# A change to a kernel

A Trainium2 kernel in Tile for eight cores. Each change is traced through the code before it is run; then its result is given, and at the end why.

## The inputs

From the reference program:

~~~python
D_MODEL = 1024
BATCH = 1
SEQ = 512
DEPTH = 1
MLA_HEADS = 8
MLA_NOPE_DIM = 64
MLA_ROPE_DIM = 32
MLA_V_DIM = 64
MLA_Q_RANK = 256
MLA_KV_RANK = 128
MOBA_HEADS = 8
MOBA_HEAD_DIM = 64
MOBA_BLOCK = 256
MOBA_TOPK = 3
MOBA_Q_CHUNK = 32
D_FF = 4 * D_MODEL
ROPE_THETA = 10000.0
NORM_EPS = 1e-6
Q_BLOCK = 128
NEG_INF = -1e30
MLA_WIDTH = MLA_HEADS * MLA_V_DIM
MOBA_WIDTH = MOBA_HEADS * MOBA_HEAD_DIM
MIX_WIDTH = MLA_WIDTH + MOBA_WIDTH
IN_COLS = MLA_Q_RANK + MLA_KV_RANK + MLA_ROPE_DIM + 3 * MOBA_WIDTH
kernel_name = 'hymba_mla_moba_sandwich_layer'
_drawn_inputs = setup_float32
def setup_float32(seed: int = 0) -> dict:
    key = jax.random.key(0)
    ks = jax.random.split(key, 14)
    def nrm(k, shape, scale):
        return jax.random.normal(k, shape, jnp.float32) * scale
    def gain(k, n):
        return 1.0 + 0.05 * jax.random.normal(k, (DEPTH, n), jnp.float32)
    return {
        'x': nrm(ks[0], (BATCH, SEQ, D_MODEL), 1.0),
        'attn_pre_g': gain(ks[1], D_MODEL),
        'w_in': nrm(ks[2], (DEPTH, D_MODEL, IN_COLS), D_MODEL ** -0.5),
        'mla_q_norm_g': gain(ks[3], MLA_Q_RANK),
        'w_mla_q_up': nrm(ks[4], (DEPTH, MLA_Q_RANK, MLA_HEADS * (MLA_NOPE_DIM + MLA_ROPE_DIM)), MLA_Q_RANK ** -0.5),
        'mla_kv_norm_g': gain(ks[5], MLA_KV_RANK),
        'w_mla_kv_up': nrm(ks[6], (DEPTH, MLA_KV_RANK, MLA_HEADS * (MLA_NOPE_DIM + MLA_V_DIM)), MLA_KV_RANK ** -0.5),
        'w_out': nrm(ks[7], (DEPTH, MIX_WIDTH, D_MODEL), MIX_WIDTH ** -0.5),
        'attn_post_g': gain(ks[8], D_MODEL),
        'mlp_pre_g': gain(ks[9], D_MODEL),
        'w_up': nrm(ks[10], (DEPTH, D_MODEL, D_FF), D_MODEL ** -0.5),
        'w_down': nrm(ks[11], (DEPTH, D_FF, D_MODEL), D_FF ** -0.5),
        'mlp_post_g': gain(ks[12], D_MODEL),
    }
def setup_float32(seed=0):
    import zlib
    import numpy as np
    out = dict(_drawn_inputs(seed))
    spreads = {}
    factors = {}
    for name, (base, spread) in spreads.items():
        noise = np.random.default_rng([zlib.crc32(name.encode()), seed]).standard_normal(out[name].shape)
        drawn = base * np.exp(spread * noise) if base else spread * noise
        out[name] = __import__('jax').numpy.asarray(drawn.astype(out[name].dtype))
    for name, factor in factors.items():
        out[name] = (out[name] * factor).astype(out[name].dtype)
    return out
def setup_inputs():
    return {k: jnp.asarray(v).astype(jnp.bfloat16) for k, v in setup_float32(0).items()}
~~~

## The kernel

This version passes the check below.

~~~python
import math
import ml_dtypes
import numpy as np
import concourse.bass as bass
from concourse import mybir
BF = mybir.dt.bfloat16
F32 = mybir.dt.float32
ACT = mybir.ActivationFunctionType
ALU = mybir.AluOpType
AX = mybir.AxisListType
GROUPS = [list(range(8))]
EPS = 1e-6
S, D = 512, 1024
def input_shard_spec():
    eight = ("core_a", "core_b", "hbm")
    return {
        "x": (None, eight, None),
        "w_mla_q_up": (None, None, eight),
        "w_mla_kv_up": (None, None, eight),
        "w_up": (None, None, eight),
        "w_down": (None, eight, None),
    }
def _tables():
    bf = ml_dtypes.bfloat16
    pos = np.arange(S, dtype=np.float32)
    def angles(half):
        inv = (1.0 / (np.float32(10000.0) ** (np.arange(half, dtype=np.float32) / np.float32(half)))).astype(np.float32)
        return pos[:, None] * inv[None, :]
    a64 = angles(32)
    a32 = angles(16)
    cs = np.concatenate([np.cos(a64).T, np.sin(a64).T], axis=1)
    tabm = np.concatenate([np.cos(a32)[:, np.arange(32) % 16].T, np.sin(a32)[:, np.arange(32) % 16].T], axis=0)
    tabm = tabm.reshape(64, 8, 2, 32).transpose(0, 2, 1, 3).reshape(64, 512).astype(bf)
    sel = np.zeros((128, 64), np.float32)
    for k in range(128):
        for e in range(2):
            sel[k, 32 * e + 16 * e + k % 16] = 1.0
    pa = np.arange(128)
    pair = ((pa[:, None] % 32 == pa[None, :] % 32) / 1024.0).astype(np.float32)
    tabs = np.concatenate([sel, pair], axis=1).astype(bf)
    kr = np.zeros((8, 64, 64), np.float32)
    for r in range(8):
        for t in range(64):
            tok = 64 * r + t
            c, s = np.cos(a32[tok]), np.sin(a32[tok])
            kr[r, t] = np.concatenate([c, c, -s, s])
    return cs.astype(bf), tabs, tabm, kr
def kernel(tc, ins, outs):
    nc = tc.nc
    PE, DVE, SC, GP, SP = nc.tensor, nc.vector, nc.scalar, nc.gpsimd, nc.sync
    ET = mybir.EngineType
    out = outs[0][0]
    names = ("cs", "tabs", "tabm", "kr")
    cs_d, tabs_d, tabm_d, kr_d = (
        nc.inline_tensor(a, name="t_" + n) for n, a in zip(names, _tables())
    )
    def low():
        return nc.allow_low_precision(reason="sums of 256 squares, accumulated in fp32, rounded once as matmul operands")
    def after(inst, earlier):
        tc.add_manual_dep(
            inst.ins,
            earlier.ins.name,
            mybir.DependencyInfo(mybir.DependencyClass.Sync, mybir.DependencyReason.DATA),
            reason="keep the DMA engines free for the exchange",
        )
    with tc.sbuf_pool(name="sb", bufs=1) as sb, tc.psum_pool(name="ps", bufs=7) as ps, tc.psum_pool(
        name="pw", bufs=1
    ) as pw:
        def T(name, shape, dt=BF):
            return sb.tile(shape, dt, name=name)
        def bank(dt=F32):
            return ps.tile([128, 1024 if dt == BF else 512], dt, name="bank", tag="bank")
        uTo = T("uTo", [128, 8, 64])
        uTg = [T(f"uTg{i}", [128, 4, 512]) for i in range(2)]
        cTo = T("cTo", [128, 4, 64])
        cTg = [T("cTg0", [128, 8, 2, 64]), T("cTg1", [128, 512])]
        kT = [T(f"kT{h}", [128, 512]) for h in range(2)]
        mixT = [T(f"mixT{e}", [128, 8, 32]) for e in range(2)]
        mixR = [T(f"mixR{e}", [128, 8, 32]) for e in range(2)]
        u2To = T("u2To", [128, 2, 2, 4, 32])
        u2Tg = [T(f"u2Tg{i}", [128, 8, (2, 2, 4, 4, 4)[i], 32]) for i in range(5)]
        yP = [T(f"yP{i}", [128, 1024]) for i in range(4)]
        yR = [T(f"yR{i}", [128, 1024]) for i in range(4)]
        oB = [T(f"oB{i}", [128, 256]) for i in range(3)]
        oG = [T(f"oG{i}", [(32, 16, 16)[i], 8, 1024]) for i in range(3)]
        shared = [uTg[0], uTg[1], *cTg, kT[0], *mixR, *u2Tg, *yR, *oG]
        wt = T("wt", [128, 512])
        def spare(dt=F32):
            return pw.tile([128, 1024 if dt == BF else 512], dt, name="spare", tag="spare")
        def warm(n, cols=512):
            wps = spare()
            for _ in range(n):
                PE.matmul(wps[:, 0:cols], wt[:, 0:128], wt[:, 0:cols], start=True, stop=True)
        with (
            tc.collective(replica_groups=GROUPS, shared_outs=[t[:] for t in shared], sems=30) as cc,
            tc.manual_schedule(engines={ET.PE, ET.SP, ET.Pool}),
        ):
            sems = iter(cc.sems)
            def exchange(dst, src, **pattern):
                sem = next(sems)
                inc = cc.remote_dma_broadcast_einops(dst, src, remote_sem=sem, **pattern)
                trigger = cc.last_trigger
                cc.wait_inc(sem, inc, acquire=[dst])
                return trigger
            DVE.memset(wt[:], 0.0)
            xn = T("xn", [64, 1024])
            SP.dma_start(out=xn[:], in_=ins["x"][0])
            w_in = ins["w_in"][0].rearrange("(k p) c -> p k c", p=128)
            wlat = T("wlat", [128, 8, 416])
            SC.dma_start(out=wlat[:, 0:4], in_=w_in[:, 0:4, 0:416])
            g8 = T("g8", [8, 128])
            SP.dma_start(out=g8[:], in_=ins["attn_pre_g"][0].rearrange("(k p) -> k p", p=128))
            SP.dma_start(out=wlat[:, 4:8], in_=w_in[:, 4:8, 0:416])
            SC.preload_act_table_set("natural_log_exp_and_others")
            ones = T("ones", [128, 128])
            DVE.memset(ones[:], 1.0)
            zeros = T("zeros", [128, 256])
            DVE.memset(zeros[:], 0.0)
            def select(dst, src, pattern, base, step, op, fill):
                GP.affine_select(
                    out=dst, in_=src, pattern=pattern, compare_op=op, fill=fill, base=base, channel_multiplier=step
                )
            ident_t = T("ident", [128, 128])
            ident = ident_t[:]
            select(ident, ones[:], [[-1, 128]], 0, 1, ALU.is_equal, 0.0)
            pid_gp = GP.partition_id()
            krt = T("krt", [64, 64], F32)
            GP.dma_start(out=krt[:], in_=kr_d[bass.ds(pid_gp, 1), :, :])
            rot_t = T("rot", [128, 128])
            rotm = rot_t[:]
            rot4 = rotm.rearrange("p (b h i) -> p b h i", b=2, h=2)
            zero4 = zeros[:, 0:128].rearrange("p (b h i) -> p b h i", b=2, h=2)
            select(rot4[:, :, 0], zero4[:, :, 0], [[-64, 2], [-1, 32]], -32, 1, ALU.not_equal, -1.0)
            select(rot4[:, :, 1], zero4[:, :, 1], [[-64, 2], [-1, 32]], 0, 1, ALU.not_equal, 1.0)
            pid = SP.partition_id()
            gl = T("gl", [4, 128])
            DVE.memset(gl[:], 1.0)
            cs = T("cs", [32, 1024])
            SP.dma_start(out=cs[:], in_=cs_d[:, :])
            wqk = T("wqk", [128, 8, 128])
            wv = T("wv", [128, 8, 64])
            SP.dma_start(out=wqk[:, :, 0:64], in_=w_in[:, :, bass.ds(pid * 64 + 416, 64)])
            SP.dma_start(out=wqk[:, :, 64:128], in_=w_in[:, :, bass.ds(pid * 64 + 928, 64)])
            SP.dma_start(out=gl[0:2, :], in_=ins["mla_q_norm_g"][0].rearrange("(k p) -> k p", p=128))
            SP.dma_start(out=gl[2:3, :], in_=ins["mla_kv_norm_g"][0].rearrange("(k p) -> k p", p=128))
            epst = T("epst", [128, 1], F32)
            DVE.memset(epst[:], EPS)
            lat = T("lat", [64, 512])
            DVE.memset(lat[:, 384:448], 0.0)
            qT = [T(f"qT{h}", [128, 512]) for h in range(2)]
            va = [T(f"va{h}", [128, 4, 65]) for h in range(2)]
            scale = [96.0**-0.5, 64.0**-0.5]
            junk = T("junk", [128, 512], F32)
            junk2 = T("junk2", [64, 512], F32)
            four = T("four", [32, 128])
            DVE.tensor_copy(
                four[:].rearrange("p (r c) -> p r c", r=4), ident[0:32, 0:32].unsqueeze(1).broadcast_to([32, 4, 32])
            )
            warm(8)
            def rsq(name, ms, lo=0, hi=128, power=-0.5, bias=None):
                ln = sb.tile([128, 1], F32, name=f"ln_{name}")
                SC.activation(ln[lo:hi], ms, ACT.Ln, bias=epst[lo:hi] if bias is None else bias)
                r = sb.tile([128, 1], F32, name=f"r_{name}")
                SC.activation(r[lo:hi], ln[lo:hi], ACT.Exp, scale=power)
                return r
            with tc.high_priority():
                ss0 = T("ss0", [64, 3], F32)
                SC.activation(junk[0:64, :], xn[:, 0:512], ACT.Square, scale=1.0 / 32.0, accum_out=ss0[:, 0:1])
                DVE.scalar_tensor_tensor(
                    junk2[:], xn[:, 512:1024], 1.0 / 1024.0, xn[:, 512:1024], ALU.mult, ALU.mult, accum_out=ss0[:, 1:2]
                )
                DVE.tensor_scalar(ss0[:, 2:3], ss0[:, 1:2], EPS, None, ALU.add)
                r0 = rsq("0", ss0[:, 0:1], 0, 64, bias=ss0[:, 2:3])
                diag = T("diag", [64, 64])
                DVE.tensor_scalar(diag[:], ident[0:64, 0:64], r0[0:64], None, ALU.mult)
            gps0 = bank(BF)
            PE.transpose(gps0[:, 0:8], g8[:], ident[0:8, 0:8])
            gT0 = T("gT0", [128, 8], F32)
            DVE.tensor_copy(gT0[:], gps0[:, 0:8])
            for i in range(2):
                tp = bank()
                for k in range(4):
                    PE.matmul(
                        tp[:, 64 * k : 64 * k + 64], xn[:, 512 * i + 128 * k : 512 * i + 128 * k + 128], diag[:], start=True, stop=True
                    )
                sent_u = DVE.tensor_tensor(
                    uTo[:, 4 * i : 4 * i + 4],
                    tp[:, 0:256].rearrange("p (k t) -> p k t", k=4),
                    gT0[:, 4 * i : 4 * i + 4].unsqueeze(2).broadcast_to([128, 4, 64]),
                    ALU.mult,
                )
                exchange(
                    uTg[i][:].rearrange("p k (r t) -> p k r t", r=8), uTo[:, 4 * i : 4 * i + 4], repeat="R p k t -> S p k R t"
                )
            mask = [T(f"mask{e}", [128, 256]) for e in range(2)]
            def make_mask(e):
                for r in range(4):
                    p = slice(32 * r, 32 * r + 32)
                    select(mask[e][p, :], zeros[p, :], [[-1, 256]], 64 * r + 32 * e, 1, ALU.is_ge, -1e30)
            make_mask(0)
            GP.memset(kT[1][64:65, :], 0.0)
            GP.memset(qT[1][64:65, :], 0.0)
            for h in range(2):
                GP.memset(va[h][:, :, 64:65], 1.0)
            wqu = T("wqu", [128, 2, 128])
            first = SP.dma_start(out=wqu[:, :, 0:96], in_=ins["w_mla_q_up"][0].rearrange("(k p) c -> p k c", p=128))
            after(first, sent_u)
            wkvu = T("wkvu", [128, 128])
            SP.dma_start(out=wkvu[:], in_=ins["w_mla_kv_up"][0])
            tabs = T("tabs", [128, 192])
            SP.dma_start(out=wv[:, 0:3], in_=w_in[:, 0:3, bass.ds(pid * 64 + 1440, 64)])
            sel = [tabs[:, 0:32], tabs[:, 32:64]]
            pair = tabs[:, 64:192]
            lps, lps2 = bank(), bank()
            for i in range(2):
                for k in range(4 * i, 4 * i + 4):
                    PE.matmul(lps[0:64, 0:256], uTo[:, k, :], wlat[:, k, 0:256], start=k == 0, stop=k == 7)
                for k in range(4 * i, 4 * i + 4):
                    PE.matmul(lps2[0:64, 0:160], uTo[:, k, :], wlat[:, k, 256:416], start=k == 0, stop=k == 7)
            cps = [bank(), bank()]
            for i in range(2):
                PE.matmul(
                    cps[i][:],
                    four[:],
                    cs[:, 512 * i : 512 * i + 512],
                    start=True,
                    stop=True,
                )
            ssl = T("ssl", [64, 2], F32)
            lnl = T("lnl", [64, 2], F32)
            rl = T("rl", [64, 2], F32)
            krr = T("krr", [64, 64], F32)
            cosq, sinq = T("cosq", [128, 512]), T("sinq", [128, 512])
            with tc.high_priority():
                SC.activation(junk[0:64, 0:256], lps[0:64, 0:256], ACT.Square, scale=1.0 / 16.0, accum_out=ssl[:, 0:1])
                SC.activation(
                    junk[0:64, 256:384], lps2[0:64, 0:128], ACT.Square, scale=128.0**-0.5, accum_out=ssl[:, 1:2]
                )
                SC.activation(lnl[:], ssl[:], ACT.Ln, bias=epst[0:64])
                SC.activation(rl[:], lnl[:], ACT.Exp, scale=-0.5)
                DVE.tensor_tensor(krr[:, 0:32], lps2[0:64, 128:160], krt[:, 0:32], ALU.mult)
                DVE.tensor_tensor(krr[:, 32:48], lps2[0:64, 144:160], krt[:, 32:48], ALU.mult)
                DVE.tensor_tensor(krr[:, 48:64], lps2[0:64, 128:144], krt[:, 48:64], ALU.mult)
                DVE.tensor_tensor(lat[:, 448:480], krr[:, 0:32], krr[:, 32:64], ALU.add)
                DVE.tensor_copy(lat[:, 480:512], lat[:, 448:480])
                DVE.tensor_scalar(lat[:, 0:256], lps[0:64, 0:256], rl[:, 0:1], None, ALU.mult)
                scaled = SC.activation(lat[:, 256:384], lps2[0:64, 0:128], ACT.Copy, scale=rl[:, 1:2])
            after(SC.activation(cosq[:], cps[0][:], ACT.Copy), scaled)
            after(SC.activation(sinq[:], cps[1][:], ACT.Copy), scaled)
            qps = bank()
            def project_qk(lo, hi):
                for k in range(lo, hi):
                    PE.matmul(qps[:], wqk[:, k, :], uTg[k // 4][:, k % 4, :], start=k == 0, stop=k == 7)
            project_qk(0, 1)
            gps1 = bank(BF)
            PE.transpose(gps1[:, 0:4], gl[:], ident[0:4, 0:4])
            gTl = T("gTl", [128, 4], F32)
            DVE.tensor_copy(gTl[:], gps1[:, 0:4])
            ltp = bank(BF)
            for j in range(4):
                PE.transpose(ltp[:, 64 * j : 64 * j + 64], lat[:, 128 * j : 128 * j + 128], ident[0:64, 0:64])
            for js in ((0, 1), (2, 3)):
                with tc.high_priority():
                    sent_c = DVE.tensor_tensor(
                        cTo[:, js[0] : js[1] + 1],
                        ltp[:, 64 * js[0] : 64 * js[1] + 64].rearrange("p (j t) -> p j t", j=2),
                        gTl[:, js[0] : js[1] + 1].unsqueeze(2).broadcast_to([128, 2, 64]),
                        ALU.mult,
                    )
            exchange(cTg[0][:], cTo[:, 0:2], repeat="R p k t -> S p R k t")
            exchange(cTg[1][:].rearrange("p (r t) -> p r t", r=8), cTo[:, 2], repeat="R p t -> S p R t")
            exchange(kT[0][64:128, :].rearrange("p (r t) -> p r t", r=8), cTo[64:128, 3], repeat="R p t -> S p R t")
            project_qk(1, 8)
            qraw = T("qraw", [128, 512])
            t1 = T("t1", [128, 512])
            t2 = T("t2", [128, 512])
            tabm = T("tabm", [128, 512])
            after(SP.dma_start(out=tabm[64:128, :], in_=tabm_d[:, :]), sent_c)
            SP.dma_start(out=wv[:, 3:8], in_=w_in[:, 3:8, bass.ds(pid * 64 + 1440, 64)])
            SP.dma_start(out=tabs[:], in_=tabs_d[:, :])
            g_rows = T("g_rows", [128, 768])
            wo = T("wo", [128, 8, 1024])
            xo = T("xo", [128, 2, 256])
            wo_d = ins["w_out"][0].rearrange("(t r p) d -> t p r d", t=2, p=64)
            def load_wo(i):
                for t in range(2):
                    SP.dma_start(out=wo[64 * t : 64 * t + 64, 4 * i : 4 * i + 4], in_=wo_d[t, :, 4 * i : 4 * i + 4])
            def load_gain(i, name):
                SP.dma_start(
                    out=g_rows[:, 256 * i : 256 * i + 256],
                    in_=ins[name][0].rearrange("(c f) -> c f", c=4).unsqueeze(1).broadcast_to([4, 32, 256]),
                )
            load_wo(0)
            load_gain(0, "attn_post_g")
            load_gain(1, "mlp_pre_g")
            load_wo(1)
            for c in range(4):
                SP.dma_start(
                    out=xo[32 * c : 32 * c + 32], in_=ins["x"][0].rearrange("(e t) (c f) -> c t e f", e=2, c=4)[c]
                )
            wup = T("wup", [128, 8, 512])
            wdn = T("wdn", [128, 4, 1024])
            wup_d = ins["w_up"][0].rearrange("(k p) c -> p k c", p=128)
            wdn_d = ins["w_down"][0].rearrange("(k p) c -> p k c", p=128)
            after(GP.tensor_scalar(wqu[:, :, 96:112], wqu[:, :, 80:96], -1.0, None, ALU.mult), sent_c)
            after(GP.tensor_copy(wqu[:, :, 112:128], wqu[:, :, 64:80]), sent_c)
            class Head:
                def __init__(self, h):
                    self.h = h
                    self.rows = (128, 65)[h]
                    self.nm = T(f"nm{h}", [128, 4], F32)
                    self.rec = T(f"rec{h}", [128, 4], F32)
                    self.p = {(e, g): T(f"p{h}{e}{g}", [128, 256 * (g + 1)]) for e in range(2) for g in range(2)}
                    self.pT = [T(f"pT{h}{e}", [128, 6, 128]) for e in range(2)]
                    self.s, self.sT, self.o = {}, {}, {}
                    self.dm = T(f"dm{h}", [128, 2, 128])
                    for g in range(2):
                        GP.memset(self.p[0, g][:, 256 * g + 224 : 256 * g + 256], 0.0)
                @staticmethod
                def keys(e, g):
                    return 256 * g + 224 + 32 * e
                def scores(self, e, g):
                    h, n_, b, n = self.h, self.rows, bank(), self.keys(e, g)
                    q = slice(256 * e + 128 * g, 256 * e + 128 * g + 128)
                    PE.matmul(b[:, 0:n], qT[h][0:n_, q], kT[h][0:n_, 0:n], start=True, stop=False)
                    PE.matmul(b[:, 256 * g : n], ident, mask[e][:, 0 : n - 256 * g], start=False, stop=True)
                    self.s[e, g] = b[:, 0:n]
                def maximum(self, e, g):
                    i = 2 * e + g
                    DVE.tensor_reduce(self.nm[:, i : i + 1], self.s[e, g], AX.X, ALU.max, negate=True)
                def probs(self, e, g):
                    i = 2 * e + g
                    SC.activation(
                        self.p[e, g][:, 0 : self.keys(e, g)], self.s[e, g], ACT.Exp, bias=self.nm[:, i : i + 1]
                    )
                def scoresT(self, g):
                    h, n_ = self.h, self.rows
                    b = self.sT[g] = bank()[:, 0 : 256 * (g + 1)].rearrange("p (k q) -> p k q", q=128)
                    for k in range(2 * g + 2):
                        PE.matmul(
                            b[:, k],
                            kT[h][0:n_, 128 * k : 128 * k + 128],
                            qT[h][0:n_, 128 * g : 128 * g + 128],
                            start=k == 0,
                            stop=False,
                        )
                    for k in range(2):
                        PE.matmul(b[:, 2 * g + k], mask[0][:, 128 * k : 128 * k + 128], ident, start=False, stop=False)
                def diagonal(self, g):
                    DVE.tensor_scalar(self.dm[:, g], ident, self.nm[:, g : g + 1], None, ALU.mult)
                def probsT(self, g):
                    n = 2 * g + 2
                    PE.matmul(
                        self.sT[g], ones[:], self.dm[:, g].unsqueeze(1).broadcast_to([128, n, 128]), start=False, stop=True
                    )
                    SC.activation(self.pT[0][:, 2 * g : 2 * g + n], self.sT[g], ACT.Exp)
                def transpose(self, e):
                    b = bank(BF)[:, 0:768].rearrange("p (j q) -> p j q", q=128)
                    for j in range(6):
                        g, k = (0, j) if j < 2 else (1, j - 2)
                        PE.transpose(b[:, j], self.p[e, g][:, 128 * k : 128 * k + 128], ident)
                    return self.pT[e][:], b
                def values(self, e):
                    b = bank()
                    for j in range(6):
                        g, k = (0, j) if j < 2 else (1, j - 2)
                        PE.matmul(
                            b[:, 65 * g : 65 * g + 65],
                            self.pT[e][:, j],
                            va[self.h][:, k, :],
                            start=k == 0,
                            stop=k == 2 * g + 1,
                        )
                    self.o[e] = b[:, 0:130].rearrange("p (g d) -> p g d", d=65)
                def reciprocal(self, e):
                    DVE.reciprocal(self.rec[:, 2 * e : 2 * e + 2].unsqueeze(2), self.o[e][:, :, 64:65])
                def normalise(self, e):
                    h = self.h
                    DVE.tensor_tensor(
                        on[e][:, :, 64 * h : 64 * h + 64],
                        self.o[e][:, :, 0:64],
                        self.rec[:, 2 * e : 2 * e + 2].unsqueeze(2).broadcast_to([128, 2, 64]),
                        ALU.mult,
                    )
            on = [T(f"on{e}", [128, 2, 128]) for e in range(2)]
            def mix(e):
                b = bank(BF)
                for g in range(2):
                    PE.transpose(b[:, 128 * g : 128 * g + 128], on[e][:, g, :], ident)
                return mixT[e][:], b[:, 0:256].rearrange("p (s t) -> p s t", t=32)
            def halves(t):
                return t.rearrange("p (e r i) -> p e r i", e=2, r=8)
            def cores(t):
                return t.rearrange("p (r e i) -> p e r i", e=2, r=8)
            def evac(pair):
                return SC.activation(*pair, ACT.Copy)
            moba, mla = Head(1), Head(0)
            gg = T("gg", [128, 256])
            xg = T("xg", [128, 2, 256])
            def project_v(ks):
                for k in ks:
                    for r in range(4):
                        PE.matmul(
                            vps[:, 64 * r : 64 * r + 64],
                            uTg[k // 4][:, k % 4, 128 * r : 128 * r + 128],
                            wv[:, k, :],
                            start=k == r == 0,
                            stop=k == 7 and r == 3,
                        )
            ss1 = T("ss1", [128, 2])
            ss2 = T("ss2", [128, 2])
            r2 = T("r2", [128, 2], F32)
            tg, tp1, ty = T("tg", [128, 2, 256], F32), T("tp1", [128, 2, 256], F32), {}
            h1 = T("h1", [128, 2, 256], F32)
            h1c = T("h1c", [128, 2, 256])
            def project_out(e):
                ty[e] = yps = bank()
                for r in range(8):
                    for c in range(4):
                        PE.matmul(
                            yps[32 * c : 32 * c + 32, 0:256],
                            mixR[e][:, r, :],
                            wo[:, r, 256 * c : 256 * c + 256],
                            start=r == 0,
                            stop=r == 7,
                            tile_position=(0, 32 * c),
                        )
            def post_out(e):
                yps = ty[e]
                with low():
                    SC.activation(junk[:, 0:256], yps[:, 0:256], ACT.Square, accum_out=ss1[:, e : e + 1])
                with tc.high_priority():
                    DVE.tensor_tensor(tg[:, e], yps[:, 0:256], gg[:], ALU.mult)
            r1 = {}
            def norm(e):
                mps = bank()
                PE.matmul(mps[:, 0:1], pair, ss1[:, e : e + 1], start=True, stop=True)
                r1[e] = rsq(f"1{e}", mps[:, 0:1])
            def h1_scaled(e):
                r = r1[e]
                for j in range(2):
                    c = slice(128 * j, 128 * j + 128)
                    DVE.scalar_tensor_tensor(h1c[:, e, c], tg[:, e, c], r[:], xg[:, e, c], ALU.mult, ALU.add)
            sent = {}
            def h1_transposed(e):
                for j in range(2):
                    c = slice(128 * j, 128 * j + 128)
                    tp = (bank if j else spare)(BF)
                    PE.transpose(tp[:, 0:128], h1c[:, e, c], ident)
                    src = tp[:, 0:128].rearrange("p (c t) -> p c t", c=4)
                    if j == 0:
                        sent[e] = SC.activation(u2To[:, e, j], src, ACT.Copy)
                    else:
                        DVE.tensor_copy(u2To[:, e, j], src)
                    if e == j == 0:
                        for i in range(2):
                            exchange(u2Tg[i][:], u2To[:, e, j, 2 * i : 2 * i + 2], repeat="R p c t -> S p R c t")
                    else:
                        exchange(u2Tg[2 * e + j + 1][:], u2To[:, e, j], repeat="R p c t -> S p R c t")
            def residual(e):
                after(DVE.tensor_tensor(tp1[:, e], ty[e][:, 0:256], g_rows[:, 0:256], ALU.mult), sent[e])
                DVE.scalar_tensor_tensor(h1[:, e], tp1[:, e], r1[e][:], xo[:, e], ALU.mult, ALU.add)
                with low():
                    SC.activation(junk[:, 0:256], h1[:, e], ACT.Square, accum_out=ss2[:, e : e + 1])
            with tc.manual_schedule(engines={ET.DVE, ET.Activation}):
                SC.activation(qraw[:], qps[:], ACT.Copy)
                DVE.tensor_tensor(t1[:], qraw[:], cosq[:], ALU.mult)
                GP.tensor_tensor(t2[:, 256:512], qraw[:, 256:512], sinq[:, 256:512], ALU.mult)
                make_mask(1)
                DVE.tensor_tensor(t2[:, 0:256], qraw[:, 0:256], sinq[:, 0:256], ALU.mult)
                mq, mk, mv, rps, vps = bank(), bank(), bank(), bank(), bank()
                for k in range(2):
                    PE.matmul(mq[:], wqu[:, k, :], cTg[0][:, :, k, :], start=k == 0, stop=k == 1)
                PE.matmul(mk[0:64, :], wkvu[:, 0:64], cTg[1][:], start=True, stop=True)
                def copy_q(h, e, src):
                    rows = src.shape[0]
                    SC.activation(halves(qT[h][0:rows, :])[:, e], cores(src)[:, e], ACT.Copy, scale=scale[h])
                copy_q(0, 0, mq[:])
                SC.activation(kT[0][0:64, :], mk[0:64, :], ACT.Copy)
                copy_q(0, 1, mq[:])
                def rope_q(e):
                    c = slice(256 * e, 256 * e + 256)
                    DVE.tensor_tensor(qT[0][64:128, c], qT[0][64:128, c], tabm[64:128, c], ALU.mult)
                rope_q(0)
                for r in range(4):
                    PE.matmul(
                        mv[:, 64 * r : 64 * r + 64],
                        cTg[1][:, 128 * r : 128 * r + 128],
                        wkvu[:, 64:128],
                        start=r == 0,
                        stop=r == 3,
                    )
                DVE.tensor_copy(va[0][:, :, 0:64], mv[:, 0:256].rearrange("p (q d) -> p q d", q=4))
                project_v(range(2))
                PE.matmul(rps[:], ident, t1[:], start=True, stop=False)
                PE.matmul(rps[:], rotm, t2[:], start=False, stop=True)
                mla.scores(0, 0)
                mla.scores(0, 1)
                copy_q(1, 0, rps[0:64, :])
                SC.activation(kT[1][0:64, :], rps[64:128, :], ACT.Copy)
                for g in range(2):
                    mla.maximum(0, g)
                    mla.probs(0, g)
                rope_q(1)
                project_v(range(2, 7))
                moba.scores(0, 0)
                moba.scores(0, 1)
                copy_q(1, 1, rps[0:64, :])
                project_v(range(7, 8))
                SC.activation(va[1][:, :, 0:64], vps[:, 0:256].rearrange("p (q d) -> p q d", q=4), ACT.Copy)
                moba.scoresT(0)
                moba.scoresT(1)
                for g in range(2):
                    moba.maximum(0, g)
                for g in range(2):
                    moba.diagonal(g)
                DVE.tensor_copy(*mla.transpose(0))
                for g in range(2):
                    moba.probsT(g)
                mla.scores(1, 0)
                mla.maximum(1, 0)
                mla.probs(1, 0)
                mla.values(0)
                mla.reciprocal(0)
                mla.normalise(0)
                moba.values(0)
                moba.reciprocal(0)
                moba.normalise(0)
                mla.scores(1, 1)
                mla.maximum(1, 1)
                GP.tensor_tensor(gg[:], g_rows[:, 0:256], g_rows[:, 256:512], ALU.mult)
                sent_m = evac(mix(0))
                exchange(mixR[0][:], mixT[0][:], rearrange="R p S t -> S p R t")
                for e in range(2):
                    GP.tensor_tensor(xg[:, e], xo[:, e], g_rows[:, 256:512], ALU.mult)
                after(SP.dma_start(out=wup[:, 0:2], in_=wup_d[:, 0:2]), sent_m)
                SP.dma_start(out=wup[:, 2:4], in_=wup_d[:, 2:4])
                SP.dma_start(out=wup[:, 4:6], in_=wup_d[:, 4:6])
                SP.dma_start(out=wup[:, 6:8], in_=wup_d[:, 6:8])
                SP.dma_start(out=wdn[:, 0:1], in_=wdn_d[:, 0:1])
                mla.probs(1, 1)
                for g in range(2):
                    moba.scores(1, g)
                    moba.maximum(1, g)
                    moba.probs(1, g)
                DVE.tensor_copy(*mla.transpose(1))
                project_out(0)
                post_out(0)
                norm(0)
                pT = moba.transpose(1)
                mla.values(1)
                warm(1)
                h1_scaled(0)
                h1_transposed(0)
                DVE.tensor_copy(*pT)
                mla.reciprocal(1)
                mla.normalise(1)
                warm(2)
                moba.values(1)
                moba.reciprocal(1)
                moba.normalise(1)
            aT = T("aT", [128, 4, 2, 256])
            def u2(e, j, c):
                return u2Tg[c // 2][:, :, c % 2, :] if e == j == 0 else u2Tg[2 * e + j + 1][:, :, c, :]
            def up(e, f, z, js, cs=range(4), between=None):
                for j in js:
                    if j == 1 and between is not None:
                        between()
                    for c in cs:
                        PE.matmul(
                            z[:, 0:256],
                            wup[:, 2 * c + j, 128 * f : 128 * f + 128],
                            u2(e, j, c).rearrange("p r (i a) -> p i r a", i=2),
                            start=j == c == 0,
                            stop=j == 1 and c == 3,
                        )
            def relu2(e, f, z):
                relu = T(f"relu{e}{f}", [128, 256], F32)
                SC.activation(relu[:], z[:, 0:256], ACT.Relu)
                DVE.scalar_tensor_tensor(aT[:, f, e], z[:, 0:256], 0.0, relu[:], ALU.max, ALU.mult)
            def down(q, h, between=None):
                c = slice(512 * h, 512 * h + 512)
                def tokens(f):
                    return aT[:, f, q // 2, 128 * (q % 2) : 128 * (q % 2) + 128]
                if q == 3 and h == 1:
                    for i in range(2):
                        dps, n = bank(), slice(512 + 256 * i, 768 + 256 * i)
                        for f in range(4):
                            PE.matmul(dps[:, 0:256], tokens(f), wdn[:, f, n], start=f == 0, stop=f == 3)
                        if i == 0:
                            DVE.tensor_copy(yP[q][:, n], dps[:, 0:256])
                        else:
                            last = SC.activation(yP[q][:, n], dps[:, 0:256], ACT.Copy)
                        exchange(yR[q][:, n], yP[q][:, n], rearrange="R (S a) f -> S (R a) f")
                else:
                    dps = bank()
                    for f in range(4):
                        PE.matmul(dps[:], tokens(f), wdn[:, f, c], start=f == 0, stop=f == 3)
                        if f == 2 and between is not None:
                            between()
                    if h == 0:
                        SC.activation(yP[q][:, c], dps[:], ACT.Copy)
                    else:
                        DVE.tensor_copy(yP[q][:, c], dps[:])
                if q == 3 and h == 0:
                    exchange(yR[q][:, c], yP[q][:, c], rearrange="R (S a) f -> S (R a) f")
                elif q < 3 and h == 1:
                    exchange(yR[q][:], yP[q][:], rearrange="R (S a) f -> S (R a) f")
                else:
                    return last if q == 3 else None
            def down_both(q, between=None):
                dps = [bank(), bank()]
                for fs in ((0, 1, 2), (3,)):
                    for h in range(2):
                        for f in fs:
                            if f == 1 and h == 1 and between is not None:
                                between()
                            PE.matmul(
                                dps[h][:],
                                aT[:, f, q // 2, 128 * (q % 2) : 128 * (q % 2) + 128],
                                wdn[:, f, 512 * h : 512 * h + 512],
                                start=f == 0,
                                stop=f == 3,
                            )
                SC.activation(yP[q][:, 0:512], dps[0][:], ACT.Copy)
                sent = DVE.tensor_copy(yP[q][:, 512:1024], dps[1][:])
                exchange(yR[q][:], yP[q][:], rearrange="R (S a) f -> S (R a) f")
                return sent
            ov = out.rearrange("(r e t) f -> e t r f", r=8, e=2)
            class Last:
                def __init__(self, n, e, quarters):
                    self.n, self.e, self.quarters = n, e, quarters
                def reduce(self, i):
                    if i == self.quarters[0]:
                        self.ps = bank()
                    for c in range(4):
                        PE.matmul(
                            self.ps[32 * c : 32 * c + 32, 0:256],
                            sel[i],
                            yR[2 * self.e + i][:, 256 * c : 256 * c + 256],
                            start=i == self.quarters[0],
                            stop=i == self.quarters[-1],
                            tile_position=(0, 32 * c),
                        )
                def squares(self):
                    e = self.e
                    self.ss = T(f"ssf{self.n}", [128, 1])
                    self.t = T(f"tf{self.n}", [128, 256], F32)
                    with tc.high_priority(), low():
                        SC.activation(
                            junk[:, 0:256], self.ps[:, 0:256], ACT.Square, scale=r2[:, e : e + 1], accum_out=self.ss[:]
                        )
                        DVE.scalar_tensor_tensor(
                            self.t[:], self.ps[:, 0:256], r2[:, e : e + 1], g_rows[:, 512:768], ALU.mult, ALU.mult
                        )
                def send(self):
                    n, e = self.n, self.e
                    with tc.high_priority():
                        mps = bank()
                        PE.matmul(mps[:, 0:1], pair, self.ss[:], start=True, stop=True)
                        r = rsq(f"f{n}", mps[:, 0:1])
                        DVE.scalar_tensor_tensor(oB[n][:], self.t[:], r[:], h1[:, e], ALU.mult, ALU.add)
                def gather(self):
                    n, lo, rows = self.n, 16 * self.quarters[0], 16 * len(self.quarters)
                    for c in range(4):
                        p = slice(32 * c + lo, 32 * c + lo + rows)
                        exchange(oG[n][:, :, 256 * c : 256 * c + 256], oB[n][p, :], repeat="R p f -> S p R f")
                def store(self, queues, behind=None):
                    lo, rows = 16 * self.quarters[0], 16 * len(self.quarters)
                    for i, queue in enumerate(queues):
                        cols = slice(512 * i, 512 * i + 512)
                        d = queue.dma_start(out=ov[self.e][lo : lo + rows, :, cols], in_=oG[self.n][:, :, cols])
                        if behind is not None:
                            after(d, behind[i])
            z = [bank() for _ in range(4)]
            with tc.manual_schedule(engines={ET.DVE, ET.Activation}):
                for f in range(4):
                    up(0, f, z[f], (0,), (0, 1))
                sent_m = evac(mix(1))
                exchange(mixR[1][:], mixT[1][:], rearrange="R p S t -> S p R t")
                after(SP.dma_start(out=wdn[:, 1:2], in_=wdn_d[:, 1:2]), sent_m)
                SP.dma_start(out=wdn[:, 2:4], in_=wdn_d[:, 2:4])
                load_gain(2, "mlp_post_g")
                for f in range(4):
                    up(0, f, z[f], (0,), (2, 3))
                residual(0)
                up(0, 0, z[0], (1,))
                relu2(0, 0, z[0])
                project_out(1)
                post_out(1)
                up(0, 1, z[1], (1,))
                relu2(0, 1, z[1])
                norm(1)
                up(0, 2, z[2], (1,))
                relu2(0, 2, z[2])
                h1_scaled(1)
                up(0, 3, z[3], (1,))
                relu2(0, 3, z[3])
                def send_h1():
                    h1_transposed(1)
                    residual(1)
                down_both(0, send_h1)
            down_both(1)
            mps2 = bank()
            PE.matmul(mps2[:, 0:2], pair, ss2[:], start=True, stop=True)
            ln2 = T("ln2", [128, 2], F32)
            SC.activation(ln2[:], mps2[:, 0:2], ACT.Ln, bias=epst[:])
            SC.activation(r2[:], ln2[:], ACT.Exp, scale=-1.0)
            first, third, fourth = Last(0, 0, (0, 1)), Last(1, 1, (0,)), Last(2, 1, (1,))
            for f in range(4):
                if f == 2:
                    first.reduce(0)
                elif f == 3:
                    first.reduce(1)
                    first.squares()
                zf = bank()
                up(1, f, zf, (0, 1))
                relu2(1, f, zf)
            first.send()
            first.gather()
            sent_y = down_both(2)
            down(3, 0)
            last = down(3, 1)
            first.store((SP, SP), (last, last))
            third.reduce(0)
            third.squares()
            warm(2)
            third.send()
            third.gather()
            fourth.reduce(1)
            fourth.squares()
            warm(2)
            fourth.send()
            third.store((SC, SC))
            fourth.gather()
            fourth.store((SP, SP))
~~~

## The check

Each version is built for the chip and then run in the instruction-level simulator with its race detector on. The run must end, and the outputs must be finite and agree with the reference within bounds. A version can fail by a data race, a semaphore race, a deadlock, NaN or inf, wrong values, a read of memory that it has not written, or a refusal by the build. The simulator fills memory that was never written with NaN and refuses most reads of bytes that still belong to an earlier tile. Tile gives a tile its slot at its first write; tiles of one tag take their slots in the order in which the code first writes them, while other ready work may be reordered; a deadlock over slots is found when the kernel is built.

## Change 1, to the kernel above

~~~diff
--- before.py
+++ after.py
@@ -78,7 +78,7 @@
         mixT = [T(f"mixT{e}", [128, 8, 32]) for e in range(2)]
         mixR = [T(f"mixR{e}", [128, 8, 32]) for e in range(2)]
         u2To = T("u2To", [128, 2, 2, 4, 32])
-        u2Tg = [T(f"u2Tg{i}", [128, 8, (2, 2, 4, 4, 4)[i], 32]) for i in range(5)]
+        u2Tg = [T(f"u2Tg{i}", [128, 8, (1, 1, 2, 4, 4, 4)[i], 32]) for i in range(6)]
         yP = [T(f"yP{i}", [128, 1024]) for i in range(4)]
         yR = [T(f"yR{i}", [128, 1024]) for i in range(4)]
         oB = [T(f"oB{i}", [128, 256]) for i in range(3)]
@@ -92,7 +92,7 @@
             for _ in range(n):
                 PE.matmul(wps[:, 0:cols], wt[:, 0:128], wt[:, 0:cols], start=True, stop=True)
         with (
-            tc.collective(replica_groups=GROUPS, shared_outs=[t[:] for t in shared], sems=30) as cc,
+            tc.collective(replica_groups=GROUPS, shared_outs=[t[:] for t in shared], sems=31) as cc,
             tc.manual_schedule(engines={ET.PE, ET.SP, ET.Pool}),
         ):
             sems = iter(cc.sems)
@@ -277,7 +277,6 @@
             tabm = T("tabm", [128, 512])
             after(SP.dma_start(out=tabm[64:128, :], in_=tabm_d[:, :]), sent_c)
             SP.dma_start(out=wv[:, 3:8], in_=w_in[:, 3:8, bass.ds(pid * 64 + 1440, 64)])
-            SP.dma_start(out=tabs[:], in_=tabs_d[:, :])
             g_rows = T("g_rows", [128, 768])
             wo = T("wo", [128, 8, 1024])
             xo = T("xo", [128, 2, 256])
@@ -294,10 +293,6 @@
             load_gain(0, "attn_post_g")
             load_gain(1, "mlp_pre_g")
             load_wo(1)
-            for c in range(4):
-                SP.dma_start(
-                    out=xo[32 * c : 32 * c + 32], in_=ins["x"][0].rearrange("(e t) (c f) -> c t e f", e=2, c=4)[c]
-                )
             wup = T("wup", [128, 8, 512])
             wdn = T("wdn", [128, 4, 1024])
             wup_d = ins["w_up"][0].rearrange("(k p) c -> p k c", p=128)
@@ -453,10 +448,10 @@
                     else:
                         DVE.tensor_copy(u2To[:, e, j], src)
                     if e == j == 0:
-                        for i in range(2):
-                            exchange(u2Tg[i][:], u2To[:, e, j, 2 * i : 2 * i + 2], repeat="R p c t -> S p R c t")
+                        for i, cs in enumerate((slice(0, 1), slice(1, 2), slice(2, 4))):
+                            exchange(u2Tg[i][:], u2To[:, e, j, cs], repeat="R p c t -> S p R c t")
                     else:
-                        exchange(u2Tg[2 * e + j + 1][:], u2To[:, e, j], repeat="R p c t -> S p R c t")
+                        exchange(u2Tg[2 * e + j + 2][:], u2To[:, e, j], repeat="R p c t -> S p R c t")
             def residual(e):
                 after(DVE.tensor_tensor(tp1[:, e], ty[e][:, 0:256], g_rows[:, 0:256], ALU.mult), sent[e])
                 DVE.scalar_tensor_tensor(h1[:, e], tp1[:, e], r1[e][:], xo[:, e], ALU.mult, ALU.add)
@@ -531,9 +526,16 @@
                 GP.tensor_tensor(gg[:], g_rows[:, 0:256], g_rows[:, 256:512], ALU.mult)
                 sent_m = evac(mix(0))
                 exchange(mixR[0][:], mixT[0][:], rearrange="R p S t -> S p R t")
+                for c in range(4):
+                    d = SP.dma_start(
+                        out=xo[32 * c : 32 * c + 32], in_=ins["x"][0].rearrange("(e t) (c f) -> c t e f", e=2, c=4)[c]
+                    )
+                    if c == 0:
+                        after(d, sent_m)
+                SP.dma_start(out=tabs[:], in_=tabs_d[:, :])
                 for e in range(2):
                     GP.tensor_tensor(xg[:, e], xo[:, e], g_rows[:, 256:512], ALU.mult)
-                after(SP.dma_start(out=wup[:, 0:2], in_=wup_d[:, 0:2]), sent_m)
+                SP.dma_start(out=wup[:, 0:2], in_=wup_d[:, 0:2])
                 SP.dma_start(out=wup[:, 2:4], in_=wup_d[:, 2:4])
                 SP.dma_start(out=wup[:, 4:6], in_=wup_d[:, 4:6])
                 SP.dma_start(out=wup[:, 6:8], in_=wup_d[:, 6:8])
@@ -561,7 +563,9 @@
                 moba.normalise(1)
             aT = T("aT", [128, 4, 2, 256])
             def u2(e, j, c):
-                return u2Tg[c // 2][:, :, c % 2, :] if e == j == 0 else u2Tg[2 * e + j + 1][:, :, c, :]
+                if e == j == 0:
+                    return u2Tg[min(c, 2)][:, :, max(c - 2, 0), :]
+                return u2Tg[2 * e + j + 2][:, :, c, :]
             def up(e, f, z, js, cs=range(4), between=None):
                 for j in js:
                     if j == 1 and between is not None:
@@ -674,8 +678,9 @@
                             after(d, behind[i])
             z = [bank() for _ in range(4)]
             with tc.manual_schedule(engines={ET.DVE, ET.Activation}):
-                for f in range(4):
-                    up(0, f, z[f], (0,), (0, 1))
+                for c in range(2):
+                    for f in range(4):
+                        up(0, f, z[f], (0,), (c,))
                 sent_m = evac(mix(1))
                 exchange(mixR[1][:], mixT[1][:], rearrange="R p S t -> S p R t")
                 after(SP.dma_start(out=wdn[:, 1:2], in_=wdn_d[:, 1:2]), sent_m)
~~~

### Trace

1. Hunks in order.
 - `u2Tg` goes from five tiles with middle sizes 2,2,4,4,4 to six with 1,1,2,4,4,4.
 - `sems=30` becomes 31.
 - The SP load of `tabs` and the four SP loads of `xo` leave the early load block.
 - `h1_transposed` sends e=j=0 in three pieces; other index `2*e+j+1` becomes `+2`.
 - The `xo` loads (first one behind `sent_m`) and the `tabs` load now follow `exchange(mixR[0]...)`; the first `wup` load loses its explicit dependency.
 - `u2` gets the new index map.
 - The first `up` loops become c outer, f inner, over PSUM banks `z[0..3]`.

2. Space and the shared list. Old bytes per partition: (2+2+4+4+4)·8·32·2 = 8192. New: (1+1+2+4+4+4)·512 = 8192. The smallest tile is 512 bytes, so padding adds nothing. `shared` uses `*u2Tg`, so the sixth tile is registered for the remote writes without a further edit.

3. Does `next(sems)` run dry, or is one left over? Calls to `exchange`: uTg 2; cTg[0], cTg[1], kT[0] make 5; mixR[0] 6; e=0 j=0 now 3, giving 9; e=0 j=1 10; e=1 two, 12; mixR[1] 13; yR[0], yR[1] from `down_both(0)` and `down_both(1)` 15; yR[2] 16; q=3 h=0 17; q=3 h=1 two, 19; three `gather` calls of four, 31. The old total by the same count is 30, matching the old constant. Each exchange takes its own semaphore, so no wait can be met by another exchange's increment.

4. Send side, e=j=0. Trip 0: `u2To[:, 0, 0, 0:1]` is [128,1,32], destination `u2Tg[0]` [128,8,1,32]; "R p c t -> S p R c t" gives p=128, R=8, c=1, t=32. Trip 1: slice 1:2 into `u2Tg[1]`, same shapes. Trip 2: slice 2:4 is [128,2,32] into [128,8,2,32]. Together the slices cover c=0..3 once. All read what `sent[e] = SC.activation(u2To[:, e, j], src, ACT.Copy)` wrote just before. Is a 64-byte run new for this kind of transfer? No: mixR has 32 bf16 elements per R, also 64 bytes. Partition is dim 0 in both operands. How the helper treats a size-1 dim is not printed.

5. Other sends: e=0 j=1 goes to index 3, e=1 j=0 to 4, e=1 j=1 to 5. Each has middle size 4, matching `u2To[:, e, j]` [128,4,32]. No tile is written twice.

6. Read side. `u2(0,0,c)`: c=0 gives tile min(0,2)=0, column max(-2,0)=0; c=1 gives tile 1, column 0; c=2 tile 2, column 0; c=3 tile 2, column 1. Those are exactly the pieces of step 4. `u2(0,1,c)` reads tile 3, `u2(1,0,c)` tile 4, `u2(1,1,c)` tile 5: same as the sends. Is the moving operand still legal? For tile 0, [128,8,32] with row step 32 is rearranged to i (step 16, count 2), r (step 32, count 8), a (step 1, count 16): 256 columns, three free dims, matching `z[:, 0:256]`. Weight slice `wup[:, 2*c+j, ...]` is unchanged, so contraction pairing holds.

7. Reordered `up`. With c=0: f=0..3 each issue one matmul, `start=j == c == 0` true, into z[0], z[1], z[2], z[3]. With c=1: four more, start false. Could a start clear another group's bits? The Trainium skill's PSUM page says a first matmul clears the written bits of its own 2 KiB bank only, and each `bank()` tile fills one bank, so the four open groups are apart. Then c=2,3 add, and j=1 c=3 stops. Each bank still sums in order c=0,1,2,3, so not even rounding order moves.

8. Slots for tag "bank". First writes were z[0], z[1], z[2], z[3], then `mix(1)`; now c=0 writes z[0..3] in that order, still before `mix(1)`. The slot sequence is identical. No release of an earlier bank (values, transposes, `project_out(0)`) depends on the interleaving of those matmuls; the four z tiles were all held across `mix(1)` already. The reordering adds no edge to a slot cycle.

9. `tabs` moved. Readers are `pair` in `norm`, in `send` and in `mps2`, and `sel` in `reduce`. `sel` and `pair` are only views when defined. The earliest executed read is `norm(0)`, written after `project_out(0)` and `post_out(0)`, later than the new `SP.dma_start(out=tabs[:], ...)`. Written before read, in code order, so the read-after-write edge exists.

10. `xo` moved. Readers: `GP.tensor_tensor(xg[:, e], xo[:, e], ...)`, which follows the four loads, and `residual`, called later. Four trips c=0..3 fill partitions 0-31, 32-63, 64-95, 96-127, all 128. No `xo` reader lies between the old and new places.

11. Can the new dependency close a cycle? The first `xo` load waits for `sent_m`, an ACT copy of `mix(0)`, which needs PE transposes of `on[0]`, in turn made from values of both heads. None of those reads `xo`, `tabs`, `xg` or `wup`. SP then runs xo, tabs, wup, wdn. GP waits at `xg` for `xo`; work behind it on GP, possibly the h1 exchange triggers (the issuing engine is not printed), is needed only after `h1_scaled(0)`, which itself needs `xg`. The mixR[0] exchange is written before `xg`, so it is not held behind it. PE at `norm(0)` waits for `tabs`, whose load waits on nothing past `sent_m`. All edges run forward.

12. `wup` without its explicit edge. That edge carries the reason "keep the DMA engines free for the exchange", which is timing. SP keeps its written order, so the issue still follows the wait of the first `xo` load. Data correctness of `wup` rests on its readers' edges in `up`, not on `sent_m`. Each `wup` slice is written once.

13. Names. In `h1_transposed`, `cs` becomes a local; that function does not use the table tile `cs`. The kernel-level loops rebind `c` and `d`; functions such as `h1_scaled`, `down` and the `Last` methods assign their own `c`, and `store` its own `d`. Nothing reads an outer `c` or `d`. The name `sent_m` is rebound later only after use.

14. Weighing. Tile sizes, semaphore count, index maps, PSUM groups and load order all agree. The riskiest new access is the one-column broadcast into `u2Tg[0]` and `u2Tg[1]`; it is closed by `u2Tg[min(c, 2)][:, :, max(c - 2, 0), :]` matching the slices (0,1), (1,2), (2,4), leaving only the unseen helper's handling of a size-1 dim. The version is expected to pass.

Verdict before the run: it passes the check (chance of passing: 88 in 100).

### Result

The version passed the check.

## Why change 1 passed

A near version read memory that it had not written, or went out of bounds:

~~~text
concourse.bass_interp.WorkerFailure: Worker process crashed during simulation: 1 (exit code 1), 2 (exit code 1), 3 (exit code 1), 4 (exit code 1), 5 (exit code 1), 6 (exit code 1), 7 (exit code 1), 8 (exit code 1)
Worker 1 raised RuntimeError: Attempt to read data for sbuf tensor xo_330 (id: 84) accessed memory that's uninitialized
(The other workers' errors are in this exception's `raised`, and on stderr.)
~~~

From that version to this one:

~~~diff
--- before.py
+++ after.py
@@ -527,6 +527,4 @@
                 sent_m = evac(mix(0))
                 exchange(mixR[0][:], mixT[0][:], rearrange="R p S t -> S p R t")
-                for e in range(2):
-                    GP.tensor_tensor(xg[:, e], xo[:, e], g_rows[:, 256:512], ALU.mult)
                 for c in range(4):
                     d = SP.dma_start(
@@ -536,4 +534,6 @@
                         after(d, sent_m)
                 SP.dma_start(out=tabs[:], in_=tabs_d[:, :])
+                for e in range(2):
+                    GP.tensor_tensor(xg[:, e], xo[:, e], g_rows[:, 256:512], ALU.mult)
                 SP.dma_start(out=wup[:, 0:2], in_=wup_d[:, 0:2])
                 SP.dma_start(out=wup[:, 2:4], in_=wup_d[:, 2:4])
~~~

The place that could most easily have broken is the late load of `xo`. The change removes the four `SP.dma_start` calls that fill `xo` from the early load block and writes them after `exchange(mixR[0][:], ...)`. The tile then has no writer in code before that point.

Its first reader is `GP.tensor_tensor(xg[:, e], xo[:, e], g_rows[:, 256:512], ALU.mult)`. In this version that loop stands after the four loads, which cover partitions 0-31, 32-63, 64-95 and 96-127. Each read therefore has an earlier writer in the trace, and Tile makes Pool wait for the SP loads. The later reader, `residual`, is called further down still.

The near version had the same loads but left the `xg` loop above them. Dependencies are taken from the order of the traced accesses, so such a read gets no edge from the loads; the later loads would only be ordered behind the read. The message fits: all eight workers crashed, and the one error printed, worker 1's, says that a read of `xo_330` "accessed memory that's uninitialized". It names the tile but not the reader. Only the `xg` multiply and `residual` read `xo`, `residual` comes after the loads in both versions, and the two versions differ only in where the `xg` loop stands, so the reader is the `xg` multiply.

The deciding rule comes from the code's order and Tile's tracking of accesses. In the kernel before the change, the early `xo` loads protected the same multiply.

On a chip. No chip run of this version is shown, and a pass in the simulator leaves that open.

The trace in hindsight. The forecast was right. Step 10 decided it: the `xg` multiplies follow the four loads, the loads fill all 128 partitions, and no `xo` reader lies between the old and new places. Step 11 adds that the load's wait on `sent_m` closes no cycle. The recounts hold: 31 exchanges, 8192 bytes for the `u2Tg` tiles before and after, and 256 moving columns. The pass settles for the simulator the doubt left in step 4, how the unprinted helper treats a dimension of size 1. It also shows that the unprinted issuing engine, left open in step 11, makes no deadlock.

To carry over. When loads of a tile are moved later in a Tile kernel, find every reader of that tile between the old and new places and confirm that each is written after the loads. A read written first gets no wait for a load written later.
